# A change to a kernel

A Trainium2 kernel in raw Bass. Each change is traced through the code before it is run; then its result is given, and at the end why.

## The inputs

From the reference program:

~~~python
D_MODEL = 1024
BATCH = 1
SEQ = 512
DEPTH = 1
D_MIX = 2 * D_MODEL
D_POOL = D_MIX // 2
D_MLSTM = D_MIX - D_POOL
POOL_WINDOWS = (2, 4, 8, 16)
N_POOL_GROUPS = len(POOL_WINDOWS)
POOL_GROUP_DIM = D_POOL // N_POOL_GROUPS
N_HEADS = 4
HEAD_DIM = D_MLSTM // N_HEADS
QKV_BLOCK = 4
N_QKV_BLOCKS = D_MLSTM // QKV_BLOCK
CONV_WIDTH = 5
CHUNK = 128
N_DIRS = 2
EPS = 1e-6
NEG_INF = -1e30
DEPTH_2 = 2
N_MIXERS = 2
HEAD_DIM_2 = 64
ROPE_THETA = 10000.0
NORM_EPS = 1e-6
NSA_HEADS = 16
NSA_KV_HEADS = 4
CMP_LEN = 32
CMP_STRIDE = 16
CMP_HIDDEN = 256
SLC_LEN = 64
SLC_TOPK = 16
WIN_LEN = 512
FORCE_BONUS = 1e4
SLC_Q_CHUNK = 16
NSA_IN_DIM = NSA_HEADS * HEAD_DIM_2 + 6 * NSA_KV_HEADS * HEAD_DIM_2 + 3 * NSA_HEADS
SWA_HEADS = 16
SWA_KV_HEADS = 2
SWA_WINDOW = 128
SWA_IN_DIM = SWA_HEADS * HEAD_DIM_2 + 2 * SWA_KV_HEADS * HEAD_DIM_2
Q_BLOCK = 128
D_FF = 2816
CONV_WIDTH_2 = 3
N_A = (DEPTH_2 + 1) // 2
N_B = DEPTH_2 // 2
_drawn_inputs = setup_inputs
def setup_inputs(seed=0):
    out = dict(first_inputs(seed))
    for name, value in second_inputs(seed + 1).items():
        if name != "x":
            out[name + "_2"] = value
    return out
def setup_inputs(seed=0):
    import zlib
    import numpy as np
    out = dict(_drawn_inputs(seed))
    spreads = {}
    factors = {'conv_b': 3.187,
     'nsa_cmp_pe_2': 6.799,
     'nsa_gate_b_2': 3.787,
     'swa_b_qkv_2': 2.982,
     'swa_sinks_2': 59.28,
     'swa_b_o_2': 23.921,
     'ffn_conv_b_2': 3.977,
     'norm_mix_2': 6.056,
     'norm_ffn_2': 2.712,
     'norm_final_2': 7.768}
    for name, (base, spread) in spreads.items():
        noise = np.random.default_rng([zlib.crc32(name.encode()), seed]).standard_normal(out[name].shape)
        drawn = base * np.exp(spread * noise) if base else spread * noise
        out[name] = __import__('jax').numpy.asarray(drawn.astype(out[name].dtype))
    for name, factor in factors.items():
        out[name] = (out[name] * factor).astype(out[name].dtype)
    return out
~~~

## The kernel

This version passes the check below. Parts that the changes do not touch are left out, as marked.

~~~python
from contextlib import ExitStack
import numpy as np
import concourse.bass as bass
from concourse import mybir
F32 = mybir.dt.float32
F32R = mybir.dt.float32r
BF16 = mybir.dt.bfloat16
ALU = mybir.AluOpType
ACT = mybir.ActivationFunctionType
AX = mybir.AxisListType
P = 128
S = 512
# ... lines 13 to 17 left out
HD = 256
# ... lines 19 to 23 left out
DH = 64
# ... lines 25 to 36 left out
W0, T0, _w, _t = {}, {}, 0, 0
for _name, _n in STAGES:
    W0[_name], T0[_name] = _w, _t
# ... lines 40 to 45 left out
IN_AT = {t: p for p, t in enumerate(IN_ORDER)}
# ... lines 47 to 57 left out
        _last[BANK[-1]] = len(BANK) - 1
EDGES = ["wo_pool", "wo_m", "nsa_o", "gu0", "swa_o", "gu1"]
LAST_TILE = {"wo_pool": KT - 1, "wo_m": KT - 1, "nsa_o": KT - 1, "gu0": 2 * FT - 1, "swa_o": KT - 1, "gu1": 2 * FT - 1}
GATED = ["nsa", "gu0", "swa", "gu1"]
LOW_LAST = [(stage, 1) for stage in GATED] + [("wo_m", 2), ("nsa_o", 2), ("swa", 2), ("swa_o", 2)]
LEFT = [4, 5, 6, 7, 2, 3, 0, 1]
def x_left(stage, k):
    return (KT - 1) * EDGES.index(stage) + k + 1
def last_in_bank(bank, stage, n):
    return max((T0[stage] + j for j in range(n) if BANK[T0[stage] + j] == bank), default=-1)
XST = [("in", 8), ("wo_pool", 8), ("wo_m", 8), ("nsa", 8), ("gu0", 8), ("down0", FT),
       ("swa", 8), ("gu1", 8), ("down1", FT)]
X0, _x = {}, 0
for _name, _n in XST:
    X0[_name] = _x
    _x += _n
COLS, _c = {}, 0
for _name, _n in [("g_in", 8), ("g_out", 8), ("pool_scale", 8), ("conv_w", 40), ("conv_b", 8), ("mh", 8),
                  ("skip", 8), ("b_gates", 1), ("g_mix0", 8), ("g_mix1", 8), ("g_ffn0", 8), ("g_ffn1", 8),
                  ("g_fin", 8), ("b_q", 8), ("b_k", 1), ("b_v", 1), ("b_o", 8), ("fcw0", 3 * FT), ("fcw1", 3 * FT),
                  ("fcb0", FT), ("fcb1", FT), ("pe_k", 32), ("pe_v", 32)]:
    COLS[_name] = _c
    _c += _n
NCOL = _c
NROW = 64
LOW_PARTS = [7, 8, 9, 10]
MERGED = {"nsa_o": 3 * KT, "swa_o": NT * KT + 3 * KT}
MERGED_PARTS = {"nsa_o": (6, 7), "swa_o": (0, 6)}
# ... lines 86 to 93 stand in the diff
    return range(max(i - 1, 0), i + 1) if swa else range(i + 1)
OUT_DVE = 6
class Steps:
    def __init__(self, eng, sem):
        self.eng, self.sem, self.n, self.off = eng, sem, 0, 0
    def mark(self, ins):
        ins.then_inc(self.sem, 1)
        self.n += 1
        return self.n
    def wait(self, n=None):
        self.eng.wait_ge(self.sem, self.off + (self.n if n is None else n))
def build(nc, a):
    with ExitStack() as ctx:
        def sb(name, shape, dt=F32):
            return ctx.enter_context(nc.sbuf_tensor("sb_" + name, shape, dt))
        def sem(name):
            return ctx.enter_context(nc.semaphore(name))
        R = sb("resid", [P, KT, S])
        XH = sb("x_hi", [P, KT, S], F32R)
        XL = sb("x_lo", [P, KT, S], F32R)
        raw = sb("raw", [P, RAW, KT, P])
        WH = sb("w_hi", [P, SPL, KT, P], F32R)
        WL = sb("w_lo", [P, SPL, KT, P], F32R)
        cols = sb("cols", [P, NCOL])
        rows = sb("rows", [P, NROW])
        ident = sb("ident", [P, P])
        ones = sb("ones", [P, P])
        identb = sb("identb", [P, P], BF16)
# ... lines 122 to 125 left out
        PS = ctx.enter_context(nc.psum_tensor("ps", [P, 8, S], F32))
# ... lines 127 to 130 left out
        def carve(at, *shape):
            n = int(np.prod(shape))
            v = arena[:, at:at + n]
# ... lines 134 to 144 left out
        H = carve(o_u, NT, 1024)
# ... lines 146 to 161 left out
        ACOL = carve(o_nm + S, 8, DH)
# ... lines 163 to 177 left out
        VS, VW = carve(o + 10240, NT, NG, DH), carve(o + 11264, NT, NG, DH)
# ... lines 179 to 183 left out
        PE_ = carve(o1 + 8192, 2, 2, S)
        PT_ = carve(o1 + 10240, 2, 2, S)
# ... lines 186 to 189 left out
        WN = carve(o2, 2, 2, P)
# ... lines 191 to 193 left out
        BDV = carve(o2 + 1792, 2, 4, DH)
# ... lines 195 to 207 left out
        four = lambda at: small[:, at:at + 16].rearrange("p (v h r) -> p v h r", h=2, r=2)
        nmr, sums = four(138), four(20)
# ... lines 210 to 228 left out
        freed = sem("freed")
# ... lines 230 to 234 left out
        dve_step = sem("dve_step")
        act_step = sem("act_step")
        normed = sem("normed")
        gained = sem("gained")
        out_d, out_p = sem("out_d"), sem("out_p")
        down_added = sem("down_added")
        bd_ready = sem("bd_ready")
        pool_in = sem("pool_in")
        conv_ready, c_ready, mz_raw, mz_ready = sem("conv_ready"), sem("c_ready"), sem("mz_raw"), sem("mz_ready")
        pooled_ready, sz_ready, pool_mm, yp_ready = sem("pooled_ready"), sem("sz_ready"), sem("pool_mm"), sem("yp_ready")
        k_mm, k_out, vt_mm, vt_out, gate_mm, g16 = (sem(x) for x in ("k_mm", "k_out", "vt_mm", "vt_out", "gate_mm", "g16"))
        qk_mm, qk_out, bdt_ready = sem("qk_mm"), sem("qk_out"), sem("bdt_ready")
        g_placed, f_rest, nm_ready, fm_ready, emt_ready, cols_mm, acol_ready = (
            sem(x) for x in ("g_placed", "f_rest", "nm_ready", "fm_ready", "emt_ready", "cols_mm", "acol_ready"))
        a_ready, yg_ready = sem("a_ready"), sem("yg_ready")
        m_bc, s_mm1, wd_ready, w_exp, p_ready, num_mm, den_ready, fwd_out, bwd_out = (
            sem(x) for x in ("m_bc", "s_mm1", "wd_ready", "w_exp", "p_ready", "num_mm", "den_ready", "fwd_out",
                             "bwd_out"))
        var_ready, hstd, inv_ready, xhat, xhat_last, yt_mm, skip_ready, yc_ready, ym_ready = (
            sem(x) for x in ("var_ready", "hstd", "inv_ready", "xhat", "xhat_last", "yt_mm", "skip_ready", "yc_ready",
                             "ym_ready"))
        kv_ready = sem("kv_ready")
        tok_t, tok_out = sem("tok_t"), sem("tok_out")
        gt_raw, gt_ready = sem("gt_raw"), sem("gt_ready")
        xv_ready = sem("xv_ready")
        xb_ready, hid_mm, hid_ready, cmp_mm, cmp_ready = (
            sem(x) for x in ("xb_ready", "hid_mm", "hid_ready", "cmp_mm", "cmp_ready"))
        cs_mm, cs_arg, cs_exp, cs_norm, cs_t, cs_tout, cs_o, cs_out = (
            sem(x) for x in ("cs_mm", "cs_arg", "cs_exp", "cs_norm", "cs_t", "cs_tout", "cs_o", "cs_out"))
        s_mm, nmax, p_exp, pt_mm, pt_d, pt_a, w_ready, w_copied, o_mm, o_done, merged = (
            sem(x) for x in ("s_mm", "nmax", "p_exp", "pt_mm", "pt_d", "pt_a", "w_ready", "w_copied",
                             "o_mm", "o_done", "merged"))
        o_step = sem("o_step")
        qb_ready, q_scaled = sem("qb_ready"), sem("q_scaled")
        sink_ready = sem("sink_ready")
        q_last = sem("q_last")
        ff_conv, ff_silu, mid_ready, down_mm = sem("ff_conv"), sem("ff_silu"), sem("mid_ready"), sem("down_mm")
        out_done = sem("out_done")
        rstd_spread, rstd_copied, sq_pairs = sem("rstd_spread"), sem("rstd_copied"), sem("sq_pairs")
        block = ctx.enter_context(nc.Block())
        def psum(bank, n=S):
            return PS[:, bank, 0:n]
        def xst(name):
            return X0[name]
        @block.sync
        def _(sp):
            def constants():
                for dst, name in ((wqkv, "wqkv"), (bdm, "bdm"), (poolw, "pool_w"),
                                  (invc, "invc"), (wg, "wg"), (ident[:], "ident"), (rows[:], "rows"),
                                  (masks32, "masks"), (cmask32, "cmask"),
                                  *[(place_w[32 * q:32 * q + 16], "place") for q in range(4)]):
                    sp.dma_start(dst, a[name]).then_inc(consts_in, 16)
            sp.dma_start(R[:, 0, :], a["x"][:, 0, :]).then_inc(x_in[0], 16)
            sp.dma_start(raw[:, 0], a["w"][stored(0)]).then_inc(raw_in[0], 16)
            for k in (2, 4, 6, 7):
                sp.dma_start(R[:, k, :], a["x"][:, k, :]).then_inc(x_in[k], 16)
            sp.dma_start(raw[:, 1], a["w"][stored(1)]).then_inc(raw_in[1], 16)
            sp.dma_start(cols[:, KT:], a["cols"][:, KT:]).then_inc(cols_in, 16)
            for w in range(2, RAW):
                sp.dma_start(raw[:, w], a["w"][stored(w)]).then_inc(raw_in[w], 16)
            sp.wait_ge(zero_set, 3)
            constants()
            for w in range(RAW, NW):
                if w == RAW:
# ... lines 299 to 307 left out
        def _(pool):
# ... lines 309 to 311 left out
            step = Steps(pool, o_step)
            def attention_out(stage, units, v0, swa):
# ... lines 314 to 316 left out
                n, groups = (1 if swa else 2), len(units) // (1 if swa else 2)
                for u in range(groups):
                    c, pairs, m, i = units[n * u]
                    t = TO[u % 2][0][:, 0:pairs]
                    at = slice(P * i, P * (i + 1))
                    pool.wait_ge(o_done, v0 + n * u + 1)
                    if not swa:
                        step.mark(nc.gpsimd.tensor_tensor(t, t, CO[:, c:c + pairs, at], ALU.add))
                        pool.wait_ge(o_done, v0 + 2 * u + 2)
                        step.wait()
                        step.mark(nc.gpsimd.tensor_tensor(t, t, TO[u % 2][1][:, 0:pairs], ALU.add))
                        step.wait()
                    for r in range(pairs):
                        step.mark(nc.gpsimd.tensor_copy(XH[:, c + r, at], t[:, r]))
                        step.wait()
                        nc.gpsimd.tensor_tensor(XL[:, c + r, at], t[:, r], XH[:, c + r, at].bitcast(F32), ALU.subtract
                                                ).then_inc(merged, 1)
                    if swa and u in LOW_PARTS:
                        part = LOW_PARTS.index(u)
                        w, ks = W0[stage] + 1, slice(2 * part, 2 * part + 2)
# ... lines 337 to 342 left out
            def gated(js):
                for j in js:
# ... lines 345 to 347 left out
            for w in range(1, NW):
# ... lines 349 to 366 left out
                if w == GATES:
                    nc.gpsimd.tensor_tensor(WH[:, w % SPL, :, DH:DH + 3 * HQ], raw[:, w % RAW, :, 0:3 * HQ],
# ... lines 369 to 378 left out
            for n, k in enumerate(range(OUT_DVE, KT)):
# ... lines 380 to 382 left out
        def _(act):
# ... lines 384 to 404 left out
            def times_gain(ready, gain, behind=None, order=range(KT)):
                for n, k in enumerate(order):
                    if behind and k < KT - 1:
                        act.wait_ge(x_free, x_left(behind, k))
# ... lines 409 to 460 left out
            step.mark(nc.scalar.activation(t[64:128], PS[64:128, 6, :], ACT.Abs))
# ... lines 462 to 471 left out
            def forward_out(h, i):
                n = NT * h + i
                act.wait_ge(den_ready, n + 1)
                nc.scalar.activation(H[:, i, HD * h:HD * (h + 1)], PS[:, 2 * (i % 3), 0:HD], ACT.Copy, scale=dn[:, 2:3]
# ... lines 476 to 480 left out
            def decay(h, j):
                act.wait_ge(wd_ready, 2 * (h + 1))
                for d in range(2):
# ... lines 484 to 490 left out
                    if others[1] > others[0]:
                        nc.scalar.activation(w[:, rest:rest + others[1] - others[0]],
                                             PS[:, 6 + d, others[0]:others[1]], ACT.Exp, bias=bias)
# ... lines 494 to 498 left out
            for h in range(HEADS - 1):
# ... lines 500 to 503 left out
                if h == HEADS - 2:
# ... lines 505 to 507 left out
                    for n in range(12):
                        hh = H[:, n % NT, HD * (n // NT):HD * (n // NT + 1)]
                        nc.scalar.activation(hh, hh, ACT.Identity, scale=rv[:, n:n + 1], bias=mb[:, n:n + 1]).then_inc(xhat, 1)
# ... lines 511 to 533 left out
            def two_squares(k):
                act.wait_ge(freed, T0["wo_m"] + k + 1)
# ... lines 536 to 544 left out
            times_gain(lambda k: (freed, T0["wo_m"] + k + 1), "g_mix0", "wo_m", range(KT - 1))
            two_squares(KT - 2)
            times_gain(lambda k: (freed, T0["wo_m"] + KT), "g_mix0", None, [KT - 1])
# ... lines 548 to 558 left out
            def compressed_tokens(tokens):
                for n in tokens:
                    for hh in range(2):
                        half, to = slice(DH * hh, DH * hh + DH), slice(DH * (n % 2), DH * (n % 2) + DH)
                        tok = VC[half].rearrange("p j (c x) -> p j x c", x=CLEN // 2)
                        out = XB[1][to, n // 2].rearrange("p (j h) c -> p h j c", h=2)
                        nc.scalar.activation(out[:, hh, :, 0:CMP], tok[:, :, n % 16, n // 16:n // 16 + CMP], ACT.Identity,
                                             bias=cols[half, COLS["pe_v"] + n:COLS["pe_v"] + n + 1]).then_inc(xv_ready, 1)
            def hidden(kv, n):
                act.wait_ge(hid_mm, n)
                nc.scalar.activation(HID[kv], PS[:, 2 + kv, 0:2 * P].rearrange("p (a b c) -> p a b c", a=2, b=NG),
                                     ACT.Gelu_apprx_tanh).then_inc(hid_ready, 1)
            for j in range(4, 16):
                high(W0["nsa"] + j + 2)
                if j == 4:
                    act.wait_ge(freed, T0["nsa"] + 2)
# ... lines 575 to 593 left out
            def values_out(n):
                act.wait_ge(tok_t, n + 2)
                g = 2 * (n % 2)
                nc.scalar.copy((VS, VW)[n // 2][:, :, g:g + 2, 0:DH], psum(7).rearrange("p (t g d) -> p t g d", t=NT, d=DH)
# ... lines 598 to 620 left out
            def attention(units, v0, swa, last_query=None):
                def exps(v):
                    c, pairs, m, i = units[v - v0]
                    n = score_columns(i, swa)
                    if v >= 2:
                        act.wait_ge(pt_mm, 2 * (v - 1))
                    for hh in range(2):
                        act.wait_ge(nmax, 2 * v + hh + 1)
                        for r in range(pairs):
                            ins = nc.scalar.activation(PE_[:, v % 2, hh, n * r:n * (r + 1)],
                                                       PS[:, 2 + 2 * (v % 2) + hh, n * r:n * (r + 1)], ACT.Exp, scale=-1.0,
                                                       bias=nmr[:, v % 4, hh, r:r + 1],
                                                       accum_out=sums[:, v % 4, hh, r:r + 1])
                        ins.then_inc(p_exp, 1)
                def evac(v):
                    c, pairs, m, i = units[v - v0]
                    n = P * pairs * len(key_tiles(i, swa))
                    act.wait_ge(pt_mm, 2 * v + 2)
                    if v >= 2:
                        act.wait_ge(o_mm, v - 1)
                    nc.scalar.copy(PT_[:, v % 2, 1, 0:n], psum(7, n)).then_inc(pt_a, 1)
                def copy_weight(v):
                    c, pairs, m, i = units[v - v0]
                    act.wait_ge(o_mm, v + 1)
                    if v >= 2:
                        act.wait_ge(o_done, v - 1)
                    nc.scalar.copy(WB[:, v % 2, 0:pairs], PS[:, v % 2, 2 * P:2 * P + P * pairs].rearrange("p (r q) -> p r q", q=P)
                                   ).then_inc(w_copied, 1)
                last = v0 + len(units)
# ... lines 650 to 654 left out
                for v in range(v0, last):
                    if v + 1 < last:
# ... lines 657 to 665 left out
                copy_weight(last - 1)
            def residual_squares(stage, q):
                done = lambda k: (freed, T0[stage] + k + 1)
# ... lines 669 to 708 left out
            times_gain(lambda k: (freed, T0["nsa_o"] + k + 1), "g_ffn0", "nsa_o")
# ... lines 710 to 722 left out
            def add_bias(j):
                if j in (0, 9):
                    act.wait_ge(freed, T0["swa"] + j + 1)
                    b, bias = TB[:, j // 9], col("b_v") if j == 0 else col("b_q", 7)
                else:
                    act.wait_ge(q_scaled, j)
                    b, bias = psum(BANK[T0["swa"] + j]), col("b_k") if j == 1 else col("b_q", j - 2)
# ... lines 730 to 737 left out
            values = psum(7).rearrange("p (t g d) -> p t g d", t=NT, d=DH)
            nc.scalar.copy(VS[:, :, 0:2, 0:DH], values).then_inc(tok_out, 1)
            act.wait_ge(sink_ready, 1)
            nc.scalar.activation(VW[:, :, 0:2, 0:DH], values, ACT.Copy, scale=but_first).then_inc(tok_out, 1)
# ... lines 742 to 752 left out
            times_gain(lambda k: (freed, T0["swa_o"] + k + 1), "g_ffn1", "swa_o")
            ffn(1, 5)
            for n, k in enumerate(LEFT):
# ... lines 756 to 762 left out
            nc.scalar.activation(tok_std, PS[:, 4:8, 0], ACT.Sqrt, scale=1.0 / D, bias=eps).then_inc(std_ready, 1)
# ... lines 764 to 772 left out
        def _(dve):
            step = Steps(dve, dve_step)
            def split_rest(x, gain, order=range(KT), at=0):
                for n, k in enumerate(order):
                    dve.wait_ge(xh_ready, X0[x] + at + n + 1)
# ... lines 778 to 784 left out
            def add_two_squares(k):
                for n, total in enumerate((RMS, rstd[:])):
# ... lines 787 to 793 left out
            def product(stage, j):
                dve.wait_ge(tile_used, W0[stage] + j + 1)
                return BANK[T0[stage] + j]
# ... lines 797 to 799 left out
            def add_residual(stage, bias=None, tiles=range(KT), behind=None):
                for k in tiles:
# ... lines 802 to 807 left out
                    if behind and k >= 1:
                        behind(k - 1)
# ... lines 810 to 812 left out
            halves = (slice(0, KT // 2), slice(KT // 2, KT))
# ... lines 814 to 828 left out
            def set_up(j):
# ... lines 830 to 840 left out
                if j == 4:
                    for dst, src in ((identb[:], ident[:]), (masks[:], masks32), (cmask[:], cmask32)):
# ... lines 843 to 861 left out
            def pool_tile(p, j):
# ... lines 863 to 871 left out
                while sh < w:
# ... lines 873 to 875 left out
                    src, dst, sh = dst, (s1 if dst is s0 else s0), 2 * sh
# ... lines 877 to 888 left out
            for p, t in enumerate(IN_ORDER[:3 * KT]):
# ... lines 890 to 916 left out
            step.mark(nc.vector.scalar_tensor_tensor(lf[64:128], PS[64:128, 6, :], 0.0, t[64:128], ALU.min, ALU.subtract))
# ... lines 918 to 921 left out
            nc.vector.tensor_tensor(A[0:64], PS[0:64, 6, :], F[0:64], ALU.subtract).then_inc(a_ready, 1)
# ... lines 923 to 938 left out
            def products(h, js):
                if h >= 1:
                    dve.wait_ge(num_mm, 8 * h)
                for j in js:
                    dve.wait_ge(s_mm1, NT * h + j + 1)
                    for d in range(2):
# ... lines 945 to 947 left out
                        nc.vector.scalar_tensor_tensor(PW[d][:, offs[d][j]:offs[d][j] + hi_ - lo_], PS[:, 2 + j, lo_:hi_],
# ... lines 949 to 955 left out
            def head_out(h):
                for i in range(NT):
                    b = 2 * (i % 3)
                    den = PS[:, b:b + 2, 256]
# ... lines 960 to 971 left out
                    nc.vector.scalar_tensor_tensor(out, PS[:, b + 1, 0:HD], dn[:, 3:4], out, ALU.mult, ALU.add
# ... lines 973 to 1011 left out
            for n in range(12, 16):
                hh = H[:, n % NT, HD * (n // NT):HD * (n // NT + 1)]
                nc.vector.tensor_scalar(hh, hh, mv[:, n, 0:1], rv[:, n:n + 1], ALU.subtract, ALU.mult).then_inc(xhat_last, 1)
# ... lines 1015 to 1038 left out
            add_residual("wo_m", tiles=range(KT - 1), behind=behind_wo_m)
# ... lines 1040 to 1059 left out
            def compressed_tokens(groups):
                pe0 = COLS["pe_k"]
                for g in groups:
                    half = slice(DH * (g % 2), DH * (g % 2) + DH)
                    tok = KC[half, g // 2].rearrange("p (c x two) -> p two x c", two=2, x=8)
                    pe = cols[half, pe0:pe0 + CLEN].rearrange("p (m two) -> p two m", two=2)
                    for par in range(2):
                        for mh in range(2):
                            ins = nc.vector.tensor_tensor(
                                XB[0][DH * par:DH * par + DH, 8 * mh:8 * mh + 8, g, 0:CMP],
                                tok[:, par, :, mh:mh + CMP],
                                pe[:, par, 8 * mh:8 * mh + 8].unsqueeze(2).broadcast_to([DH, 8, CMP]), ALU.add)
                            ins.then_inc(xb_ready, 1)
            t0 = T0["nsa"]
# ... lines 1074 to 1083 left out
            for n, out in enumerate((KS[:, 0], KS[:, 1], KW[:, 0], KW[:, 1])):
# ... lines 1085 to 1088 left out
            def compressed_keys():
                dve.wait_ge(cmp_mm, 1)
                for odd in range(2):
                    q = slice(DH * odd, DH * odd + DH)
                    nc.vector.tensor_copy(BDK[q, :, CP * odd:CP * odd + CP],
                                          PS[q, 2, 2 * P:3 * P].rearrange("p (g o c) -> p g o c", g=2, o=2)[:, :, odd]
                                          ).then_inc(cmp_ready, 1)
            def compressed_values():
                dve.wait_ge(cmp_mm, 2)
                for r in range(4):
                    q = slice(32 * r, 32 * r + 32)
                    nc.vector.tensor_copy(BDV[q, :, r, :], PS[q, 4, 0:2 * P].rearrange("p (g d) -> p g d", g=2)[:, :, 0:DH]
                                          ).then_inc(cmp_ready, 1)
            for n in range(8):
                rotary(psum(product("nsa", 8 + n)), csr, snr, QN[:, n], float(DH) ** -0.5, t0 + 9 + n)
# ... lines 1104 to 1108 left out
            def c_arg(i):
                s_ = PS[:, 2:4, :].rearrange("p a (r c) -> p a r c", c=P)[:, :, :, 0:2 * CP]
# ... lines 1111 to 1158 left out
            halves = psum(7).rearrange("p (t o x) -> p t o x", o=2, x=DH)[:, :, :, 0:48]
# ... lines 1160 to 1168 left out
            tokens(3)
            c_arg(3)
            c_norm(2)
            c_norm(3)
            tokens(4)
            def last_chunk():
                for gp in range(2):
                    dve.wait_ge(cs_o, 2 * NT - 1 + gp)
                    nc.vector.tensor_copy(CO[:, 4 * gp:4 * gp + 4, P * (NT - 1):S], psum(4 + gp).rearrange("p (c t) -> p c t", t=P)
                                          ).then_inc(cs_out, 1)
            def attention(units, v0, swa, queries=None):
                def maxima(v):
                    c, pairs, m, i = units[v - v0]
                    n = pairs * score_columns(i, swa)
                    dve.wait_ge(s_mm, v + 1)
                    b = 2 + 2 * (v % 2)
                    s_ = PS[:, b:b + 2, 0:n].rearrange("p h (r n) -> p h r n", r=pairs)
                    low = nmr[:, v % 4, :, 0:pairs]
                    n = score_columns(i, swa)
                    mask = banded if swa and i >= 1 else causal[:, S - n:S]
                    if swa:
                        step.mark(nc.vector.tensor_copy(s_[:, :, :, 0], rows[:, 48:64].rearrange("p (h c) -> p h c", h=2)[:, :, c:c + pairs]))
                        step.wait()
                    for hh in range(2):
                        for r in range(pairs):
                            ins = nc.vector.tensor_tensor_reduce(s_[:, hh, r], s_[:, hh, r], mask, -1.0, 3e38, ALU.add, ALU.min,
                                                                 low[:, hh, r:r + 1])
                        ins.then_inc(nmax, 1)
# ... lines 1197 to 1203 stand in the diff
                def weight(v):
                    c, pairs, m, i = units[v - v0]
                    dve.wait_ge(p_exp, 2 * v + 2)
                    total, inv = sums[:, v % 4, :, 0:pairs], tot[:, :, 0:pairs]
                    out = WN[:, v % 2, 0:pairs].rearrange("p r (h d) -> p h r d", d=DH)
                    spread = lambda x: x.unsqueeze(3).broadcast_to([P, 2, pairs, DH])
                    if v >= 2:
                        dve.wait_ge(o_mm, v - 1)
                    if swa:
                        step.mark(nc.vector.reciprocal(inv, total))
                        step.wait()
                        nc.vector.tensor_copy(out, spread(inv)).then_inc(w_ready, 1)
                    else:
                        g = GT[:, i].rearrange("p (g r x) -> p g r x", g=NG, x=3)
                        g = g[:, 2 * (c // 4):2 * (c // 4) + 2, c % 4:c % 4 + pairs, 1 + m]
                        step.mark(nc.vector.reciprocal(inv, total))
                        step.wait()
                        nc.vector.tensor_tensor(out, spread(inv), spread(g), ALU.mult).then_inc(w_ready, 1)
                    dve.wait_ge(w_ready, v + 1)
                def output(v):
                    c, pairs, m, i = units[v - v0]
                    dve.wait_ge(o_mm, v + 1)
                    u = (v - v0) // (1 if swa else 2)
                    if u >= 2:
                        dve.wait_ge(merged, chunks[u - 2])
                    dve.wait_ge(w_copied, v + 1)
                    nc.vector.tensor_tensor(TO[u % 2][m][:, 0:pairs], PS[:, v % 2, 0:P * pairs].rearrange("p (r q) -> p r q", q=P),
                                            WB[:, v % 2, 0:pairs], ALU.mult).then_inc(o_done, 1)
                chunks, done = [], NT * KT if swa else 0
                for c, pairs, m, i in units:
                    if m == (0 if swa else 1):
                        done += pairs
                        chunks.append(done)
                last = v0 + len(units)
# ... lines 1238 to 1249 left out
                for v in range(v0, last):
                    if v + 2 < last:
                        maxima(v + 2)
                    if v + 1 < last:
                        evac(v + 1)
                        weight(v + 1)
                    if v > v0:
                        output(v - 1)
                    if queries and 1 <= v - v0 <= 4:
                        queries(1 + v - v0)
                output(last - 1)
            def banded_mask():
                step.mark(nc.vector.tensor_scalar(but_first, ident[:, 0:1], -1.0, 1.0, ALU.mult, ALU.add))
# ... lines 1263 to 1265 left out
            def ffn(layer):
                st, t0 = f"gu{layer}", T0[f"gu{layer}"]
# ... lines 1268 to 1303 left out
                for n, k in enumerate(LEFT):
# ... lines 1305 to 1314 left out
            add_residual("nsa_o", tiles=range(KT - 1), behind=lambda k: k and add_square(3, k))
# ... lines 1316 to 1327 left out
            t0 = T0["swa"]
# ... lines 1329 to 1335 left out
            def turned(j):
                dve.wait_ge(qb_ready, j + 1)
                rotary(psum(BANK[t0 + j]), cs, sn, KS[:, 0] if j == 1 else QN[:, j - 2],
                       1.0 if j == 1 else float(DH) ** -0.5, t0 + j + 1)
            def queries(n):
                if n == 0:
                    turned(8)
                if n == 1:
                    scaled(9)
                if n == 2:
                    dve.wait_ge(qb_ready, 10)
                    step.mark(nc.vector.scalar_tensor_tensor(TS, TB[:, 1], -(float(DH) ** -0.5), sn, ALU.mult, ALU.mult))
                if n == 3:
                    step.wait()
                    step.mark(nc.vector.scalar_tensor_tensor(TB[:, 1], TB[:, 1], float(DH) ** -0.5, cs, ALU.mult, ALU.mult))
# ... lines 1351 to 1357 left out
            for j in range(2, 9):
                scaled(j)
                turned(j - 1)
            attention(SWA_UNITS, len(NSA_UNITS), True, queries)
            add_residual("swa_o", "b_o", tiles=range(KT - 1), behind=lambda k: k and add_square(5, k))
# ... lines 1363 to 1380 left out
        def _(pe):
# ... lines 1382 to 1394 left out
            def channel_major(stage, j, n):
                w, t = W0[stage] + j, T0[stage] + j
# ... lines 1397 to 1400 left out
                if j == 0 and stage != "in" and stage not in MERGED:
                    for n_, k in enumerate(order):
# ... lines 1403 to 1405 left out
                    for n_, k in enumerate(order):
# ... lines 1407 to 1410 left out
                if w == GATES:
                    for x in (XH, XL):
                        for k in range(KT):
                            ins = mm(psum(BANK[t]), WH[:, s, k], x[:, k], start=(x is XH and k == 0), stop=(x is XL and k == KT - 1))
                    ins.then_inc(tile_used, 1)
                    return
                if (stage, j) in LOW_LAST:
                    for x in (XH, XL):
                        for k in range(KT):
                            mm(psum(BANK[t]), WH[:, s, k], x[:, k], start=(x is XH and k == 0), stop=False)
# ... lines 1421 to 1486 left out
            def merged_part(stage, j, ks):
                w, t = W0[stage] + j, T0[stage] + j
# ... lines 1489 to 1498 left out
            def linear(stage, n=KT, q=None, first=0):
                for j in range(first, n):
# ... lines 1501 to 1504 left out
                    if j == {"in": 3, "swa": 2}.get(stage, 1) and q is not None:
# ... lines 1506 to 1512 left out
            def first_two(stage):
                w, t = W0[stage], T0[stage]
                s0, s1 = w % SPL, (w + 1) % SPL
                order = list(enumerate(LEFT if stage == "swa" else range(KT)))
# ... lines 1517 to 1539 left out
            def hidden_product(kv):
                pe.wait_ge(*((xv_ready, 64) if kv else (xb_ready, 16)))
                pe.wait_ge(consts_in, 16 * 18)
                for ht in range(2):
                    for m in range(16):
                        ins = mm(PS[:, 2 + kv, P * ht:P * (ht + 1)], CW1[kv][:, m, P * ht:P * (ht + 1)],
                                 XB[kv][:, m].rearrange("p g c -> p (g c)"), start=(m == 0), stop=(m == 15))
                ins.then_inc(hid_mm, 1)
            def compressed_values():
                pe.wait_ge(kv_ready, 1)
                pe.wait_ge(freed, T0["nsa"] + 15)
                for gp in range(2):
                    for ht in range(2):
                        ins = mm(PS[:, 4, P * gp:P * (gp + 1)], HIDR[:, 2 * ht + gp].rearrange("p r c -> p (r c)"),
                                 CW2[:, 1, ht], start=(ht == 0), stop=(ht == 1))
                ins.then_inc(cmp_mm, 1)
            def turn_values(n, src, ready, value, bank_free):
# ... lines 1557 to 1559 left out
                for i in range(NT):
                    ins = nc.tensor.transpose(PS[:, 7, P * i:P * (i + 1)], src[:, P * i:P * (i + 1)], ident[:])
                ins.then_inc(tok_t, 1)
            def head_scores(h, js=range(NT)):
                for j in js:
# ... lines 1565 to 1570 left out
            def merge_maps(n):
# ... lines 1572 to 1574 left out
                for j in range(4 * n, 4 * n + 4):
                    ins = mm(PS[:, 7, P * (j % 4):P * (j % 4) + P], BDT[1][:, j], BDT[0][:, j], start=True, stop=True)
# ... lines 1577 to 1592 left out
            for j in range(KT):
# ... lines 1594 to 1601 left out
                for i in range(NT):
                    ins = mm(PS[:, 5, P * i:P * (i + 1)], U[:, j, UPAD + P * i:UPAD + P * (i + 1)],
                             BD[2][:, j].rearrange("p a b -> p (a b)"), start=True, stop=True)
                ins.then_inc(vt_mm, 1)
                if j % 2 == 1:
                    for q in range(4):
                        n = j - 1 + q // 2
                        ins = mm(PS[32 * q:32 * q + 32, 7, :], wgm[:, 16 * (q % 2) + n], U[:, n, UPAD:UPAD + S] if q % 2 else C[:, n],
# ... lines 1610 to 1621 left out
            def maxima_rows(h):
# ... lines 1623 to 1629 left out
                for d in range(2):
                    q = slice(32 * d, 32 * d + 32)
                    mm(psum(6 + d), ident[q, 32 * d + h:32 * d + h + 1].broadcast_to([32, P]), NM[q], start=True, stop=True
                       ).then_inc(m_bc, 1)
            def numerator(h, i, d):
                js = range(i + 1) if d == 0 else range(i, NT)
                for j in js:
                    at = offs[d][j] + (P * (i - j) if d == 0 else P * i)
                    ins = mm(PS[:, 2 * (i % 3) + d, 0:257], PW[d][:, at:at + P], V1[:, j, h], start=(j == js[0]), stop=(j == js[-1]))
                return ins
            def numerators(h):
# ... lines 1641 to 1644 left out
                if early:
                    pe.wait_ge(freed, T0["wo_pool"] + 6)
# ... lines 1647 to 1650 left out
                for i in range(NT):
# ... lines 1652 to 1657 left out
                    for d in range(2):
                        if i == 0:
                            pe.wait_ge(freed, T0["wo_pool"] + (3 + d if h == 0 else min(4 + h, 6)))
                        numerator(h, i, d).then_inc(num_mm, 1)
            def turn_head(j):
# ... lines 1663 to 1671 left out
                for i in range(NT):
                    ins = nc.tensor.transpose(PS[:, TURNED[j], P * i:P * (i + 1)], H[:, i, P * j:P * (j + 1)], ident[:])
# ... lines 1674 to 1676 left out
            pe.wait_ge(freed, T0["wo_pool"] + 2)
            for n, src in ((0, gr[3]), (1, gr[5])):
                for i in range(NT):
                    ins = nc.tensor.transpose(PS[:, 1, 64 * (4 * n + i):64 * (4 * n + i) + 64], src[0:64, P * i:P * (i + 1)],
                                              ident[0:64, 0:64])
# ... lines 1682 to 1710 left out
            for ht in range(2):
                ins = mm(PS[:, 2, 2 * P:3 * P], CW2[:, 0, ht], HID[0][:, ht].rearrange("p g c -> p (g c)"), start=(ht == 0), stop=(ht == 1))
# ... lines 1713 to 1715 left out
            def c_scores(i):
                if i == 0:
                    pe.wait_ge(freed, T0["nsa"] + 16)
# ... lines 1719 to 1721 left out
                for gp in range(2):
                    mm(psum(2 + gp).rearrange("p (r c) -> p r c", c=P), identb[:],
                       cmask[:, i].unsqueeze(1).broadcast_to([P, 4, P]), start=True, stop=False)
                    for r in range(4):
                        ins = mm(PS[:, 2 + gp, P * r:P * (r + 1)], QN[:, 4 * gp + r, P * i:P * (i + 1)], BDK[:, gp],
                                 start=False, stop=(r == 3))
                ins.then_inc(cs_mm, 1)
            def c_turn(i):
# ... lines 1730 to 1732 left out
                for n in range(4):
                    ins = nc.tensor.transpose(PS[:, 6, P * n:P * (n + 1)],
                                              SX[i % 2][:, 4 * n:4 * n + 4].rearrange("p r c -> p (r c)"), ident[:])
                ins.then_inc(cs_t, 1)
            def c_out(i):
                pe.wait_ge(cs_tout, i + 1)
                pe.wait_ge(cmp_ready, 6)
                for c in range(KT):
# ... lines 1741 to 1743 left out
                    ins = mm(PS[:, 4 + gp, P * r:P * (r + 1)], BDV[:, gp, 2 * (c % 2):2 * (c % 2) + 2].rearrange("p r d -> p (r d)"),
# ... lines 1745 to 1747 left out
            def last_tile_part(ks):
                w, t = W0["nsa"] + 20, T0["nsa"] + 20
# ... lines 1750 to 1758 left out
            t0 = T0["nsa"]
# ... lines 1760 to 1774 left out
            turn_values(3, TM, freed, t0 + 20, 3)
            c_out(1)
            c_turn(2)
            last_tile_part(range(4, KT))
            c_out(2)
            c_turn(3)
            def last_chunk():
                turn_values(4, TS, freed, t0 + 21, 4)
                c_out(3)
                pe.wait_ge(tok_out, 4)
                pe.wait_ge(freed, T0["nsa_o"])
            def attention(stage, units, v0, swa, lead=None, last_tile=None):
                def score(v):
                    c, pairs, m, i = units[v - v0]
                    js = key_tiles(i, swa)
                    n, k0 = score_columns(i, swa), P * js[0]
                    K = KS[:, 0] if swa else (KS, KW)[m][:, c // 4]
                    if v - v0 >= 2 or v >= 2 and not swa:
                        pe.wait_ge(p_exp, 2 * (v - 1))
                    if swa:
                        pe.wait_ge(*((q_last, 1) if c == 6 else (freed, T0["swa"] + 2 + c + pairs)))
                    if swa and v == v0 + 1:
                        pe.wait_ge(freed, T0["swa"] + 7)
                    s_ = [PS[:, 2 + 2 * (v % 2) + hh, 0:n * pairs].rearrange("p (r n) -> p r n", r=pairs) for hh in range(2)]
                    to = 1 if swa else 0
                    k1 = k0 + P * len(js)
                    for r in range(pairs):
                        for hh in range(2):
                            half = slice(DH * hh, DH * hh + DH)
# ... lines 1804 to 1836 stand in the diff
                score(v0)
                if lead:
                    lead()
                    turn(v0)
                    pe.wait_ge(cs_out, 2 * NT)
                score(v0 + 1)
                if last_tile:
                    last_tile()
                    pe.wait_ge(freed, T0["swa"] + 8)
                    pe.wait_ge(tok_out, 6)
                    turn(v0)
                for v in range(v0, last):
                    if v + 2 < last:
                        score(v + 2)
# ... lines 1851 to 1864 stand in the diff
                merged_part(stage, 0, range(most, KT))
                merged_part(stage, 1, range(3, KT))
            def ffn(layer, q):
                st, sd = f"gu{layer}", f"down{layer}"
                w0, t0, x0 = W0[st], T0[st], X0[st]
                wd, xd = W0[sd], X0[sd]
                linear(st, 2 * FT, q)
                order = sorted(range(KT), key=lambda k: last_in_bank(k, st, 2 * FT))
                for f in range(FT):
                    s, x = (wd + f) % SPL, f % 4
                    pe.wait_ge(tile_split, wd + f)
                    pe.wait_ge(xh_ready, xd + f + 1)
                    if f == 0:
                        for k in order:
                            if last_in_bank(k, st, 2 * FT) >= 0:
                                pe.wait_ge(freed, last_in_bank(k, st, 2 * FT) + 1)
                            mm(psum(k), WH[:, s, k], XH[:, x], start=True, stop=False)
                            mm(psum(k), WL[:, s, k], XH[:, x], start=False, stop=False)
                        pe.wait_ge(xl_ready, xd + 1)
                        for k in order:
                            ins = mm(psum(k), WH[:, s, k], XL[:, x], start=False, stop=False)
                        ins.then_inc(tile_used, 1)
                        continue
                    pe.wait_ge(xl_ready, xd + f + 1)
                    for n, k in enumerate(LEFT if f == FT - 1 else range(KT)):
                        mm(psum(k), WH[:, s, k], XH[:, x], start=False, stop=False)
                        mm(psum(k), WH[:, s, k], XL[:, x], start=False, stop=False)
                        ins = mm(psum(k), WL[:, s, k], XH[:, x], start=False, stop=(f == FT - 1))
# ... lines 1893 to 1897 left out
            pe.wait_ge(o_done, len(NSA_UNITS))
            linear("nsa_o", first=2)
# ... lines 1900 to 1903 left out
            linear("swa", 9, 4, first=2)
            attention("swa_o", SWA_UNITS, len(NSA_UNITS), True, None, lambda: channel_major("swa", 9, 10))
            pe.wait_ge(o_done, len(NSA_UNITS) + len(SWA_UNITS))
            linear("swa_o", first=2)
            ffn(1, 5)
            pe.wait_ge(down_added, KT + 4)
            for n, squares in enumerate((SQ6[0], SQ6[2], RMS)):
                pe.wait_ge(*((sq_pairs, n + 1) if n < 2 else (sq_acc, 7 * 6 + 3)))
                for i in range(NT):
                    ins = mm(PS[:, 4 + i, 0:1], squares[:, P * i:P * (i + 1)], ones[:, 0:1], start=(n == 0), stop=(n == 2))
# ... lines 1914 to 1916 left out
            for bank in (2, 3):
                for i in range(NT):
                    ins = nc.tensor.transpose(PS[:, bank, P * i:P * (i + 1)], tok_rstd[:, i:i + 1].broadcast_to([P, P]), ident[:])
# ... lines 1920 to 1927 left out
def _constants():
# ... lines 1929 to 1941 left out
    inv = np.float32(10000.0) ** (-np.arange(0, DH, 2, dtype=np.float32) / np.float32(DH))
# ... lines 1943 to 1950 left out
    return {
        "ident": np.eye(P, dtype=np.float32),
# ... lines 1953 to 1957 left out
def _layout(i):
# ... lines 1959 to 1961 left out
    head_nsa = [(2 * (c // 4) + hh) * 4 + c % 4 for c in range(8) for hh in range(2)]
    head_swa = [hh * 8 + c for c in range(8) for hh in range(2)]
    rot = lambda heads: np.concatenate([h * DH + PERM for h in heads])
    flat = lambda heads: np.concatenate([h * DH + np.arange(DH) for h in heads])
    nw = f["nsa_w_in_2"][0]
    kv = lambda n: nw[:, HQ * DH + 256 * n:HQ * DH + 256 * (n + 1)]
    gates = np.zeros((D, P), np.float32)
    gates[:, 0:48] = nw[:, HQ * DH + 6 * 256:]
    k4, k2 = rot(range(4)), rot(range(2))
    nsa = np.concatenate([kv(1), kv(0)[:, k4], kv(2)[:, k4], kv(4)[:, k4], nw[:, :HQ * DH][:, rot(head_nsa)],
                          gates, kv(3), kv(5)], 1)
    sw, sbias = f["swa_w_qkv_2"][0], f["swa_b_qkv_2"][0]
    swa = np.concatenate([sw[:, HQ * DH:HQ * DH + P][:, k2], sw[:, :HQ * DH][:, rot(head_swa)], sw[:, HQ * DH + P:]], 1)
# ... lines 1975 to 1987 left out
    for name, v in (("g_in", f["norm_in_g"][0]), ("g_out", f["norm_out_g"]), ("pool_scale", f["pool_scale"][0]),
# ... lines 1989 to 1991 left out
                    ("b_q", sbias[:HQ * DH][rot(head_swa)]), ("b_k", sbias[HQ * DH:HQ * DH + P][k2]),
                    ("b_v", sbias[HQ * DH + P:]),
# ... lines 1994 to 2000 left out
    row = np.concatenate([f["nsa_gate_b_2"][0], f["swa_sinks_2"][0]])
    w1, w2 = f["nsa_cmp_w1_2"][0], f["nsa_cmp_w2_2"][0]
    w1 = [w1[0].reshape(CLEN, DH, 256)[:, PERM].reshape(16, P, 256), w1[1].reshape(16, P, 256)]
# ... lines 2004 to 2026 left out
~~~

## The check

Each version is built for the chip and then run in the instruction-level simulator with its race detector on. The run must end, and the outputs must be finite and agree with the reference within bounds. A version can fail by a data race, a semaphore race, a deadlock, NaN or inf, wrong values, a read of memory that it has not written, or a refusal by the build. The simulator fills memory that was never written with NaN and refuses most reads of bytes that still belong to an earlier tile. The race detector takes semaphore waits and drains, with what follows from them, as order. Queue order serves between TensorE's matmuls and transposes, except in the row-tile case below; on another engine it does not order a compute instruction's write after an earlier compute instruction's read, whatever the distance. It also counts as data races, when nothing orders them, two engines on one PSUM bank and 32-partition quadrant, reads included; two matmuls from different row tiles of one tiling mode into one bank and quadrant; and two Pool instructions in which different Q7 cores both read or both write the same 16 partitions, the cores being counted from each operand's start partition. A wait on an engine's compute instruction covers its earlier compute instructions. Most reads of SBUF or PSUM bytes last written under another tensor's name are refused, padding included.

## Change 1, to the kernel above

~~~diff
--- before.py
+++ after.py
@@ -86,8 +86,7 @@
 TURNED = [6, 7, 4, 5, 0, 1, 6, 7]
 NSA_UNITS = [(c, 1 if i >= 2 else 2, m, i) for i in range(NT) for c in range(0, 8, 1 if i >= 2 else 2) for m in range(2)]
 SWA_UNITS = [(c, 2, 0, i) for cs_, is_ in (((0, 2, 4), (1, 2, 0)), ((6,), (0, 1, 2)), ((0, 2, 4, 6), (3,))) for i in is_ for c in cs_]
-def maxima_done(v):
-    return 2 * v + 2
+HALVES = (slice(0, P // 2), slice(P // 2, P))
 def score_columns(i, swa):
     return P * len(key_tiles(i, swa)) + (1 if swa and i == 0 else 0)
 def key_tiles(i, swa):
@@ -1197,7 +1196,7 @@
                 def evac(v):
                     c, pairs, m, i = units[v - v0]
                     n = P * pairs * len(key_tiles(i, swa))
-                    dve.wait_ge(pt_mm, 2 * v + 1)
+                    dve.wait_ge(pt_mm, 2 * v + 2)
                     if v >= 2:
                         dve.wait_ge(o_mm, v - 1)
                     nc.vector.tensor_copy(PT_[:, v % 2, 0, 0:n], psum(6, n)).then_inc(pt_d, 1)
@@ -1804,33 +1803,46 @@
                             ins = mm(s_[hh][:, r, to:n], QN[half, c + r, P * i:P * (i + 1)], K[half, k1 - n + to:k1],
                                      start=(r == 0), stop=(r == pairs - 1))
                     ins.then_inc(s_mm, 1)
-                def turn(v):
+                def turn(v, behind=None):
                     c, pairs, m, i = units[v - v0]
+                    js, n = key_tiles(i, swa), score_columns(i, swa)
+                    blocks = pairs * len(js)
                     for hh in range(2):
                         pe.wait_ge(p_exp, 2 * v + hh + 1)
-                        if v >= 1:
-                            pe.wait_ge(pt_a if hh else pt_d, v)
-                        js, n = key_tiles(i, swa), score_columns(i, swa)
-                        for b in range(pairs * len(js)):
-                            at = n * (b // len(js) + 1) - P * (len(js) - b % len(js))
-                            ins = nc.tensor.transpose(PS[:, 6 + hh, P * b:P * (b + 1)], PE_[:, v % 2, hh, at:at + P], ident[:])
+                        if v >= 1 and hh == 0:
+                            pe.wait_ge(pt_d, v)
+                            pe.wait_ge(pt_a, v)
+                        for b in range(blocks):
+                            at, to = n * (b // len(js) + 1) - P * (len(js) - b % len(js)), DH * (blocks * hh + b)
+                            for q, rows_ in enumerate(HALVES):
+                                ins = nc.tensor.transpose(PS[:, 6 + q, to:to + DH], PE_[rows_, v % 2, hh, at:at + P], ident[rows_, rows_])
                         ins.then_inc(pt_mm, 1)
-                def output(v):
+                        if behind is not None:
+                            turn_weight(behind, HALVES[hh])
+                def turn_weight(v, rows_):
+                    if v >= 2:
+                        pe.wait_ge(o_done, v - 1)
+                    if last_tile and v < v0 + 2:
+                        pe.wait_ge(freed, T0["swa"] + 9 + v - v0)
+                    pe.wait_ge(w_ready, v + 1)
+                    for r in range(units[v - v0][1]):
+                        to = P * (2 + r)
+                        nc.tensor.transpose(PS[:, v % 2, to + rows_.start:to + rows_.stop], WN[rows_, v % 2, r], ident[rows_, rows_])
+                def output(v, turned):
                     c, pairs, m, i = units[v - v0]
                     pe.wait_ge(pt_d, v + 1)
                     pe.wait_ge(pt_a, v + 1)
-                    if v >= 2:
-                        pe.wait_ge(o_done, v - 1)
-                    pe.wait_ge(w_ready, v + 1)
-                    for r in range(pairs):
-                        nc.tensor.transpose(PS[:, v % 2, P * (2 + r):P * (3 + r)], WN[:, v % 2, r], ident[:])
+                    if not turned:
+                        turn_weight(v, slice(0, P))
                     js = key_tiles(i, swa)
+                    blocks = pairs * len(js)
                     for n, j in enumerate(js):
                         V = VW if (j < i if swa else m) else VS
                         for hh in range(2):
                             g = hh if swa else 2 * (c // 4) + hh
-                            pt = PT_[:, v % 2, hh, 0:P * pairs * len(js)].rearrange("p (r j q) -> p j r q", r=pairs, q=P)
-                            ins = mm(PS[DH * hh:DH * hh + DH, v % 2, 0:P * pairs].rearrange("p (r q) -> p r q", q=P), V[:, j, g],
+                            pt = PT_[:, v % 2, :, DH * blocks * hh:DH * blocks * (hh + 1)].rearrange(
+                                "p h (r j q) -> p j r h q", r=pairs, q=DH)
+                            ins = mm(PS[DH * hh:DH * hh + DH, v % 2, 0:P * pairs].rearrange("p (r h q) -> p r h q", h=2, q=DH), V[:, j, g],
                                      pt[:, n], start=(n == 0), stop=(n == len(js) - 1))
                     ins.then_inc(o_mm, 1)
                 last = v0 + len(units)
@@ -1851,14 +1863,13 @@
                     if v + 2 == last and not swa:
                         pe.wait_ge(p_exp, 2 * (last - 1))
                         merged_part(stage, 0, range(MERGED_PARTS[stage][0]))
-                    if v == v0 and not swa:
-                        output(v)
+                    first = v == v0 and not swa
+                    if first:
+                        output(v, False)
                     if v + 1 < last:
-                        turn(v + 1)
-                    if last_tile and v < v0 + 2:
-                        pe.wait_ge(freed, T0["swa"] + 9 + v - v0)
-                    if v > v0 or swa:
-                        output(v)
+                        turn(v + 1, None if first else v)
+                    if not first:
+                        output(v, v + 1 < last)
                 early, most = MERGED_PARTS[stage]
                 merged_part(stage, 0, range(early, most))
                 merged_part(stage, 1, range(3))
~~~

### Trace

1. The hunks, in order.
   - `maxima_done` goes and `HALVES` (0:64, 64:128) comes.
   - The DVE `evac` waits `pt_mm` at `2 * v + 2` instead of `2 * v + 1`.
   - PE `turn` splits each 128x128 transpose of `PE_` into two 64-row transposes, into banks 6 and 7 by query half. It waits `pt_d` and `pt_a` once, and takes `behind`.
   - A new `turn_weight` transposes `WN` into bank `v % 2`, columns 256 up. It carries the `o_done`, `freed` and `w_ready` waits that stood at or before `output`.
   - `output` reads `PT_` with a new pattern and calls `turn_weight` only if not already turned.
   - The unit loop passes `behind` and drops its own `freed` wait.

2. `HALVES`: no printed line calls `maxima_done`. The lower-case `halves` names elsewhere are different names. Closed on the printed lines.

3. Layout of banks 6 and 7. With pairs=2 and two key tiles, blocks=4. For hh=0, `to` is 0, 64, 128, 192; for hh=1 it is 256 to 448. Each bank is filled to 512 columns, and `evac` copies n = 128*2*2 = 512. With pairs=1 and four key tiles, blocks is again 4. With i=0 in NSA, pairs=2 and one tile, blocks=2 and n=256, which equals 64*2*2. Everything that is copied has been written.

4. Does `output` read the layout right? `PT_[:, v % 2, :, DH*blocks*hh : ...]` has the query half as its h axis, and "(r j q)" has q=64, r the pair and j the key tile. The order b = r*len(js)+j agrees. The target "p (r h q)" puts half 0 at columns 0:64 and half 1 at 64:128 of each pair, which matches the query order. The reordering keeps the values.

5. Operands of a split transpose: the input is 64 partitions by 128, the identity is `ident[rows_, rows_]` starting at the same partition (0 or 64), and the output is 128 partitions by 64 columns. The two halves sit at row positions 0 and 64. The Trainium skill's tensor engine page takes the row from where the SBUF operands start, so these are two different row tiles of one tiling mode.

6. Do the `PE_` transposes collide in banks 6 and 7? q=0 always starts at partition 0 and writes bank 6; q=1 starts at 64 and writes bank 7. Over hh=0 and hh=1 each bank sees one row tile only. From unit v-1 to v, `pt_d` >= v and `pt_a` >= v stand before the first transpose, so both evacuations have finished. The DVE and ACT copies both wait for `2 * v + 2`, the increment after hh=1, since each bank now holds both hh. The dropped separate waits are covered by waiting for both before hh=0.

7. `PE_` reuse: `exps(v)` waits `pt_mm` >= 2*(v-1), which is reached when `turn(v-2)` has ended. A wait on a PE instruction covers its earlier ones, so the row-0 transposes are included.

8. Deadlock? `turn(v+1, v)` waits, between its halves, for `w_ready` >= v+1 and `o_done` >= v-1. On DVE, `weight(v)` is in trip v-1 after `evac(v)`, which needs only `turn(v)`. `output(v-2)` is also in trip v-1, before `evac(v+1)`. Neither needs `turn(v+1)` hh=1. The ACT loop order and DVE prologue are left out; the printed DVE order shows no cycle. For `freed`, v0 asks for 9 and v0+1 for 10 above T0, and the same counts were required before; where tile 9's increment falls is not printed.

9. Now bank `v % 2` under `turn_weight`. For NSA (v0=0), v=0 is `first`: `output(0, False)` calls `turn_weight(0, slice(0, P))`, one full-height transpose per pair, and `turn(1, None)` does none. At v=1, `turn(2, 1)` runs.
   - hh=0: 64-row transposes of `PE_` unit 2, then `turn_weight(1, 0:64)`, writing `PS[:, 1, 256:320]` and, with pairs=2, 384:448.
   - hh=1: wait `p_exp` >= 6, more `PE_` transposes, then `turn_weight(1, 64:128)`, writing `PS[:, 1, 320:384]` and 448:512.
   
   The first comes from row tile 0 and the second from row tile 64. Both write all 128 partitions of bank 1, so every quadrant is shared, though the columns are disjoint.

10. Does a wait order these two? After the hh=0 weight transposes, PE passes `p_exp` >= 6. ACT's `exps(2)` waits `pt_mm` >= 2 and `nmax`; neither follows from the weight transposes just issued. `o_done` and `w_ready` in the second call have the same thresholds as in the first, so they were already met. The first PE increment after the row-0 weight transposes is `pt_mm` at the end of hh=1; no PE wait before the second weight half returns from it. No full-height instruction stands between them either: everything in `turn` is 64 rows high.

11. Could queue order serve? Across row tiles of one tiling mode in one bank and quadrant it does not under the check. The Trainium skill's PSUM page states that different row tiles may not access one bank at once and that software must synchronise them; disjoint columns do not help, since the collision goes by bank and quadrant. The same pair recurs on middle trips: v=2 uses bank 0, v=3 bank 1, each with two row tiles and no wait. In SWA it recurs from v0 on, as `first` is false there. The last unit has `turned` False and uses one full-height transpose per pair, so it is free of it.

12. Bytes read in `output`: the weight copy on ACT waits `o_mm` >= v+1, after both halves, so its read is ordered. The V matmuls are 128 rows high and follow in another tiling mode. Reuse of bank `v % 2` after unit v-2 is held by `o_done` >= v-1. `WN` is overwritten by `weight(v)` only after `o_mm` >= v-1, whose matmul is later than both weight halves of v-2.

13. Weighing: addressing, evacuation and waits trace out sound, and banks 6 and 7 are properly divided by row tile. The weight transposes are not: two row tiles of one mode write bank `v % 2` in the same quadrants with only queue order between them. It is structural and appears already at the second NSA unit. The forecast is a data race, a PSUM bank conflict between row tiles.

Verdict before the run: it fails with a data race (chance of passing: 10 in 100).

### Result

The version failed with a data race.

~~~text
PsumBankConflict: PSUM bank conflict (core 0): PE WRITE(ps) and the earlier PE WRITE(ps) both use PSUM bank 1, partitions 0-31, and nothing orders them: the earlier instruction is PE instruction #2130 and engine PE is only synchronized with PE instructions through #2120. PSUM collision: two Tensor Engine matmuls from different row tiles (stationary operands at SBUF partitions 0 and 64, tiling mode 64x128) write the same PSUM bank quadrant (partitions 0-127 and 0-127) without ordering. The PE array runs different row tiles of one tiling mode concurrently; on trn2 this is NRT error 1004 (PSUM_COLLISION) at 4 or more fp32 columns per matmul and silently wrong sums at 1-2 columns.
Prior Instruction I-9491 :  PE Matmult out=[dt.float32@ps_set+896:[[4096, 128], [1, 64]]] in=[dt.float32@sb_ident_set:[[128, 64], [1, 64]], dt.float32@sb_arena_set+26560:[[30712, 64], [1, 128]]] start_tensor_calc=True stop_tensor_calc=True is_transpose=True tile_size=(64, 128) tile_position=(0, 0) 
Current Instruction I-9498 :  PE Matmult wait:S[w_ready]>=2 out=[dt.float32@ps_set+832:[[4096, 128], [1, 64]]] in=[dt.float32@sb_ident_set+8256:[[128, 64], [1, 64]], dt.float32@sb_arena_set+1992000:[[30712, 64], [1, 128]]] start_tensor_calc=True stop_tensor_calc=True is_transpose=True tile_size=(64, 128) tile_position=(64, 0) 
~~~

## Trying a fix

Steps 9 and 10 found this. #2130 is `turn_weight(1, HALVES[1])` after `w_ready>=2`, writing offset 832, bank 1 column 320. Prior I-9491 is its row-0 half at 896, column 384. A `pt_mm` wait covering hh=1's increment orders them and keeps both halves, for every later unit too.

~~~diff
--- before.py
+++ after.py
@@ -1819,4 +1819,6 @@
                         ins.then_inc(pt_mm, 1)
                         if behind is not None:
+                            if hh:
+                                pe.wait_ge(pt_mm, 2 * v + 2)
                             turn_weight(behind, HALVES[hh])
                 def turn_weight(v, rows_):
~~~

The increment that makes `pt_mm` 2 * v + 2 is issued after the row-0 weight transposes and before the wait, so the wait covers them and cannot deadlock by itself. Only PE increments `pt_mm`, and its next increment follows the wait. The next unit in the same bank is held by `o_done`. The remaining risk is a fault hidden behind this one, most likely around the left-out prologue or the earlier `freed` wait. Chance of passing: 85 in 100.

The patched version passed the check.

The pass confirms that the `pt_mm` wait orders the two weight halves in the simulator; the patched version was not run on a chip. In the cause, "#2130 is `turn_weight(1, HALVES[1])`" is false: the message calls "the earlier instruction" #2130, so it is the row-0 half. The try's statement that only PE increments `pt_mm` rests on the printed lines; others are left out. The patch cures the fault and keeps the split. It gives up overlap of the row-64 weight half with hh=1's `PE_` transposes, which the fault did not require.

## Why change 1 failed

Queue order does not serve across row tiles of one tiling mode in one bank and quadrant: the check's rules say so, as does the Trainium skill's PSUM page. Before the change, `nc.tensor.transpose(..., WN[:, v % 2, r], ident[:])` was one full-height tile. A chip is exposed too: the page reports error 1004 at four or more columns, and these transposes have 64. Whether the two overlap in time there is not run.

The trace in hindsight. The forecast was right, and for the reported cause. Steps 9 to 11 decided it, and they hold. Step 8 rested on left-out ACT lines and the DVE prologue, and did not see where tile 9 increments `freed`. Its statement that `evac(v)` needs only `turn(v)` is false: from v = 2 on, `evac(v)` also waits `o_mm` >= v-1. PE's `output(v-2)` gives that count before `turn(v+1, v)` begins, so this wait adds no cycle. The patched version keeps those waits and passes, so in the simulator they neither hang nor race. The same pass supports the address arithmetic of steps 3 and 4 and the bank split of step 6. No second fault was named.

To carry over. Where two TensorE writes of one tiling mode come from different row tiles, as when a full-height transpose is split into row halves, check that they share no 32-partition quadrant of one PSUM bank, or that a wait for the first one's completion or an explicit drain stands between them. Disjoint columns and queue order do not order different row tiles of one tiling mode.
